# A change to a kernel

A Trainium2 kernel in raw Bass. Each change is traced through the code before it is run; then its result is given, and at the end why.

## The inputs

From the reference program:

~~~python
D_MODEL = 1024
BATCH = 1
SEQ = 256
DEPTH = 1
N_META = 16
BLOCK = 128
PAD_FRONT = BLOCK - N_META
N_HEADS = 8
QK_NOPE = 64
QK_ROPE = 32
V_DIM = 64
Q_LORA = 256
KV_LORA = 128
ROPE_THETA = 10000.0
ATTN_SCALE = (QK_NOPE + QK_ROPE) ** -0.5
ATTN_WIDTH = N_HEADS * V_DIM
CONV_DIM = 512
CONV_GROUPS = 8
CONV_W = 3
MIX_WIDTH = ATTN_WIDTH + CONV_DIM
IN_COLS = Q_LORA + KV_LORA + QK_ROPE + 3 * CONV_DIM
SPLITS = [Q_LORA, Q_LORA + KV_LORA, Q_LORA + KV_LORA + QK_ROPE,
          Q_LORA + KV_LORA + QK_ROPE + CONV_DIM, Q_LORA + KV_LORA + QK_ROPE + 2 * CONV_DIM]
N_GROUPS = 4
EXPERTS_PER_GROUP = 8
N_EXPERTS = N_GROUPS * EXPERTS_PER_GROUP
TOP_K = 2
D_FF = 256
EPS = 1e-6
NEG_INF = -1e30
POOL_WIDTH = 512
POOL_WINDOWS = (2, 4, 8, 16)
N_POOL_GROUPS = len(POOL_WINDOWS)
POOL_GROUP = POOL_WIDTH // N_POOL_GROUPS
N_Q_HEADS = 8
N_KV_HEADS = 2
HEAD_DIM = 64
Q_GROUP = N_Q_HEADS // N_KV_HEADS
Q_WIDTH = N_Q_HEADS * HEAD_DIM
KV_WIDTH = N_KV_HEADS * HEAD_DIM
def setup_inputs(seed=0):
    out = dict(first_inputs(seed))
    for name, value in second_inputs(seed + 1).items():
        if name != "x":
            out[name + "_2"] = value
    return out
def setup_inputs(seed=0):
    import zlib
    import numpy as np
    out = dict(_drawn_inputs(seed))
    spreads = {}
    factors = {'b_group_router': 4.423,
     'b_expert_router': 2.716,
     'norm_mix_2': 3.51,
     'pool_scale_2': 4.219,
     'sink_2': 64.0,
     'norm_ffn_2': 8.0}
    for name, (base, spread) in spreads.items():
        noise = np.random.default_rng([zlib.crc32(name.encode()), seed]).standard_normal(out[name].shape)
        drawn = base * np.exp(spread * noise) if base else spread * noise
        out[name] = __import__('jax').numpy.asarray(drawn.astype(out[name].dtype))
    for name, factor in factors.items():
        out[name] = (out[name] * factor).astype(out[name].dtype)
    return out
~~~

## The kernel

This version passes the check below. Parts that the changes do not touch are left out, as marked.

~~~python
from contextlib import ExitStack
import concourse.bass as bass
from concourse import mybir
F32 = mybir.dt.float32
F32R = mybir.dt.float32r
I32 = mybir.dt.int32
ALU = mybir.AluOpType
ACT = mybir.ActivationFunctionType
AX = mybir.AxisListType
P = 128
D = 1024
DT = D // P
TOK = 256
NT = TOK // P
# ... lines 15 to 26 left out
GROUPS, PER_GROUP, EXPERTS, FF = 4, 8, 32, 256
CAP = 32
PAIRS = PER_GROUP // 4
# ... lines 30 to 39 left out
SLOT = 2048
WORK = 17408
B1 = 17
Q_SLOT = 4
SPLIT1 = 12
MOE_GROUP = PAIRS * Q_SLOTS
B2 = 21
FFN_SLOTS = 3 * F2T // 2
SH_GATE, SH_UP, SH_DOWN = B1 - 3, B1 - 2, B1 - 1
# ... lines 49 to 59 stand in the diff
AGAIN_AT = ASIDE_END + SLOTS
AGAIN_END = AGAIN_AT + AGAIN
ASIDE_FROM = WORK - ASIDE_WORK * SLOT
STREAM = B1 + GROUPS * MOE_GROUP + B2 + FFN_SLOTS
C_ID = 0
C_FREQ = C_ID + P
C_POS = C_FREQ + ROPE // 2
# ... lines 67 to 77 left out
V_GMIX = 0
V_GQ = V_GMIX + DT
# ... lines 80 to 82 left out
V_GCONV = V_GATT + CT
V_GFFN = V_GCONV + CT
V_GMIX2 = V_GFFN + DT
V_GFFN2 = V_GMIX2 + DT
V_PSC = V_GFFN2 + DT
# ... lines 88 to 98 left out
def two_blocks(nc, x, meta, consts, small, gains, positions, stream, out):
    ctx = ExitStack()
    with ctx:
# ... lines 102 to 105 left out
        ring = sb("ring", [P, SLOTS, SLOT])
# ... lines 107 to 110 left out
        extra = sb("extra", [P, EXTRA, SLOT])
        extra_r = nc.alloc_sbuf_tensor_at("extra_r", [P, EXTRA, SLOT], F32R, offset=nc.sbuf_base - 4 * EXTRA * SLOT)
# ... lines 113 to 126 left out
        xh = halved(single[:, rows_at:], NT, D)
        xl = halved(single[:, rows_at + NT * D:], NT, D)
        sel = halved(single[:, rows_at + 2 * NT * D:], NT, PER_GROUP * CAP)
        selT = halved(single[:, rows_at + 2 * NT * D + NT * PER_GROUP * CAP:], PAIRS, TOK)
        assert rows_at + 2 * NT * D + NT * PER_GROUP * CAP + PAIRS * TOK == 3 * SLOT
# ... lines 132 to 139 left out
        def cut(*shape, dt=F32):
            n = 1
            for s in shape:
                n *= s
            a = (work if dt is F32 else work_r)[:, top[0]:top[0] + n]
            top[0] += n
            assert top[0] <= WORK, top
            if len(shape) == 2:
                return a.rearrange("p (a b) -> p a b", b=shape[1])
            return a
        ps = ctx.enter_context(nc.psum_tensor("ps", [P, 8, 512], F32))
# ... lines 151 to 199 left out
        sg_s, hs_tok, hs = (late[:, i * NT * FF:(i + 1) * NT * FF].rearrange("p (a b) -> p a b", b=w)
                            for i, w in enumerate((FF, FF, TOK)))
        sg = cut(FF)
        htok = cut(FF)
        hid = turned_w[:, 2 * SLOT:2 * SLOT + FF].rearrange("p (a b) -> p a b", b=P)
        logit = cut(NT, GROUPS + EXPERTS)
        rankp = cut(NT, EXPERTS)
# ... lines 207 to 212 stand in the diff
        xn2 = cut(NT, D)
        squares_at = top[0]
        at_hi, at_lo = cut(CT, TOK, dt=F32R), cut(CT, TOK, dt=F32R)
        squares = work[:, squares_at:squares_at + NT * D].rearrange("p (a b) -> p a b", b=D)
        yp_hi, yp_lo = cut(4, TOK, dt=F32R), cut(4, TOK, dt=F32R)
        q2T = cut(CT, TOK)
# ... lines 219 to 243 left out
        ssb, msb, rsb = scol(2), scol(2), scol(2)
# ... lines 245 to 256 left out
        const_in, const2_in, gain_in = sem("const_in"), sem("const2_in"), sem("gain_in")
        full = [sem(f"slot_full{i}") for i in range(SLOTS)]
        full2 = [sem(f"slot2_full{i}") for i in range(SLOTS)]
        used, split_used = sem("slots_used"), sem("split_used")
        names = """init ss_done rs_done xn_done turn_ps turn_act turn_dve z_ps z_sb rz_done zn_done kr_done
            conv_ps gc_sb conv_done convg_done mrg_high t3_ps c_sb kr_sb q_ps q_sb kn_ps kn_sb v_ps v_sb qr_done
            qt_ps qt_act qt_dve s_ps pad_done cu_done nm_done e_done p_done pt_ps pt_sb o_ps sq_done ssm_ps msm_done
            rsm_done mix_ps mix_done h1_done xh_done xl_done hst_ps hst_sb lg_ps route_a route_b
            chosen_done rank_ps rounds_done sgu_ps ssg_done hs_done cms_done gmix_done gmoe_done dve_step pool_step sin_in tab_done
            sel_done rank_step st_ps st_sb xg_ps xg_act xg_dve gu_ps sg_done ht_done ht_ps hid_done y_ps yh_done yl_done
# ... lines 267 to 270 left out
        def is_aside(n):
            return ASIDE_AT <= n < ASIDE_END or AGAIN_AT <= n < AGAIN_END
        def aside_number(n):
            return n - ASIDE_AT - 1 if n < ASIDE_END else n - AGAIN_AT
        def ring_number(n):
            return n if n < ASIDE_AT else n - ASIDE if n < AGAIN_AT else n - ASIDE - AGAIN
        def ring_entry(r):
            return r if r < ASIDE_AT else r + ASIDE if r + ASIDE < AGAIN_AT else r + ASIDE + AGAIN
        def home(n):
            if not is_aside(n):
                return ring[:, ring_number(n) % SLOTS, :]
            i = aside_number(n)
            if i < 0:
# ... lines 284 to 291 stand in the diff
            return work[:, at:at + SLOT]
        def slot_ready(eng, n):
            if n == ASIDE_AT:
# ... lines 295 to 302 stand in the diff
                eng.wait_ge(full[ring_number(n) % SLOTS], 16 * (ring_number(n) // SLOTS + 1))
        def count2(n):
            return 16 * (n // SLOTS + 2 + (1 if n % SLOTS < AGAIN else 0))
        def split_slot(k):
            if k < SPLIT1:
                n = k if k < Q_SLOT else k + 2
# ... lines 309 to 316 left out
        def split_high_half(act, k, half):
# ... lines 318 to 323 left out
            act.activation(w_hi[k % HIGHS][:, a], ring[:, place, a], ACT.Copy).then_inc(s["whi_done"], 1)
        def split_low_half(dve, k, half):
# ... lines 326 to 328 left out
            dve.tensor_tensor(ring_r[:, place, a], ring[:, place, a], w_hi[k % HIGHS][:, a].bitcast(F32), ALU.subtract
# ... lines 330 to 335 left out
        def entry_at(n):
            if n < MOE_AT or n > SH_DOWN_AT:
# ... lines 338 to 354 left out
        def attention_out(act, hp):
            act.wait_ge(s["o_ps"], 4 * (hp + 1))
            act.activation(mrg_hi[:, hp, :], ps[:, 6 + hp % 2, 0:TOK], ACT.Copy, scale=vec[:, V_GATT + hp:V_GATT + hp + 1])
            act.activation(sq[:, hp, :], ps[:, 6 + hp % 2, 0:TOK], ACT.Square).then_inc(s["sq_done"], 1)
        def attention_low(dve, hp):
            dve.wait_ge(s["sq_done"], CT + hp + 1)
            dve.scalar_tensor_tensor(mrg_lo[:, hp, :], ps[:, 6 + hp % 2, 0:TOK], vec[:, V_GATT + hp:V_GATT + hp + 1],
                                     mrg_hi[:, hp, :].bitcast(F32), ALU.mult, ALU.subtract).then_inc(s["att_low"], 1)
        def attention2_out(act, hp):
            act.wait_ge(s["o2_ps"], 4 * (hp + 1))
            act.activation(at_hi[:, hp, :], ps[:, 6 + hp % 2, 0:TOK], ACT.Copy).then_inc(s["o2_sb"], 1)
        def attention2_low(dve, hp):
            dve.wait_ge(s["o2_sb"], hp + 1)
            dve.tensor_tensor(at_lo[:, hp, :], ps[:, 6 + hp % 2, 0:TOK], at_hi[:, hp, :].bitcast(F32), ALU.subtract
# ... lines 369 to 371 left out
        def q2_high(act, c):
            act.wait_ge(s["q2_sb"], c + 1)
            for hd in (2 * c, 2 * c + 1):
                rows = q2_rows(hd, 0)
                last = act.activation(q2_split[rows, hd, :], q2T[rows, c, :], ACT.Copy)
            last.then_inc(s["qk_high"], 1)
        def q2_low(dve, c):
            dve.wait_ge(s["qk_high"], c + 1)
            for hd in (2 * c, 2 * c + 1):
                rows = q2_rows(hd, 0)
                last = dve.tensor_tensor(q2_split[q2_rows(hd, 1), hd, :], q2T[rows, c, :], q2_split[rows, hd, :].bitcast(F32),
                                         ALU.subtract)
            last.then_inc(s["qk_low"], 1)
        def k2_high(act, kv):
            act.wait_ge(s["q2_sb"], CT + 1)
            rows = slice(kv * HD, (kv + 1) * HD)
            for other in (kv, 1 - kv):
                act.activation(k2_split[other * HD:(other + 1) * HD, kv, :], k2T[rows, :], ACT.Copy).then_inc(s["qk_high"], 1)
        def k2_low(dve, kv):
# ... lines 391 to 393 left out
            for odd in (kv, 1 - kv):
                to = slice(odd * HD, (odd + 1) * HD)
                last = dve.tensor_tensor(k2_split[to, 2 + 2 * kv + odd, :], k2T[rows, :], k2_split[rows, kv, :].bitcast(F32),
                                         ALU.subtract)
# ... lines 398 to 417 left out
        @block.sync
        def _(sp):
            sp.dma_start(cst[:, 0:C_FIRST], consts[:, 0:C_FIRST]).then_inc(x_in, 16)
            sp.dma_start(h[:, 0, :], x[0:P, :]).then_inc(x_in, 16)
            sp.dma_start(h[:, 1, :], x[P:TOK, :]).then_inc(x1_in, 16)
            for n in range(2):
# ... lines 424 to 431 stand in the diff
                    if n >= AGAIN_AT:
                        sp.wait_ge(used, aside[1] + n - AGAIN_AT + 1)
                    if n == aside[5]:
                        sp.wait_ge(s["conv_done"], CT)
                    if n == aside[4]:
                        sp.wait_ge(s["convg_done"], CT)
                    if n == aside[1]:
                        sp.wait_ge(s["o_ps"], 2 * HEADS)
                    if n == aside[6]:
                        sp.wait_ge(s["mix_ps"], 2 * NT)
                    if n == aside[8]:
                        sp.wait_ge(s["h1_done"], 2 * NT)
                    if n == aside[9]:
# ... lines 445 to 450 stand in the diff
                    sp.dma_start(home(n), stream[entry_at(n)]).then_inc(x1_in if n == aside[0] else full2[aside_number(n)], 16)
                    continue
                gone = ring_entry(ring_number(n) - SLOTS)
                if 0 <= gone < Q_SLOT:
                    sp.wait_ge(split_used, gone + 1)
                elif gone == SPLIT1 + 1:
                    sp.wait_ge(s["mix_ps"], 2 * NT)
                elif Q_SLOT + 2 <= gone < SPLIT1 + 1:
                    sp.wait_ge(split_used, gone - 2 + 1)
                elif gone >= 0:
                    sp.wait_ge(used, gone + 1)
                sp.dma_start(home(n), stream[entry_at(n)]).then_inc(full[ring_number(n) % SLOTS], 16)
            sp.wait_ge(s["rounds_done"], 1)
            rounds = sp.value_load(rounds_i[0:1, 0:1], min_val=1, max_val=ROUNDS)
            with sp.Fori(LOOPED, rounds * GROUPS) as it:
                g = sp.snap(it % GROUPS)
                for k in range(MOE_GROUP):
                    n = B1 + LOOPED * MOE_GROUP + k
                    sp.wait_ge(used, it * MOE_GROUP + (B1 + k - SLOTS + 1))
                    sp.dma_start(home(n), stream[bass.ds(g * MOE_GROUP + B1 + k, 1)].rearrange("a p f -> p (a f)")
                                 ).then_inc(full[ring_number(n) % SLOTS], 16)
            sp.dma_start(gain[:], gains[:, 1, :]).then_inc(gain_in, 16)
            for n in range(B2 + FFN_SLOTS):
                if n < SLOTS:
                    sp.wait_ge(used, rounds * (GROUPS * MOE_GROUP) + (B1 + n - SLOTS + 1))
                else:
                    sp.wait_ge(split_used, SPLIT1 + n - SLOTS + 1)
                sp.dma_start(ring[:, place2(n), :], stream[B1 + GROUPS * MOE_GROUP + n]
                             ).then_inc(full2[n % SLOTS], 16)
            for n in range(2):
                sp.wait_ge(s["y_done"], n + 1)
                sp.dma_start(out[0:P, n * 512:(n + 1) * 512], xn2[:, 0, n * 512:(n + 1) * 512]).then_inc(out_st, 16)
            sp.wait_ge(s["y_left"], 1)
            sp.dma_start(out[P:TOK, 512:D], xn2[:, 1, 512:D]).then_inc(out_st, 16)
            sp.wait_ge(out_st, 16 * 2 * NT)
        @block.scalar
        def _(act):
            act.dma_start(meta_raw, meta).then_inc(x_in, 16)
            act.dma_start(vec[:, 0:V_RB], small[:, 0:V_RB]).then_inc(const_in, 16)
            act.dma_start(pos_i[:], positions).then_inc(const_in, 16)
            act.wait_ge(s["init"], 2)
            act.activation(conv_scale[:, 0:1], conv_scale[:, 0:1], ACT.Copy)
            act.wait_ge(const_in, 32)
            for t in range(DT):
                act.wait_ge(s["turn_ps"], t + 1)
                act.activation(x_hi[:, t, :], ps[:, t, 0:COLS], ACT.Copy,
                               scale=vec[:, V_GMIX + t:V_GMIX + t + 1]).then_inc(s["turn_act"], 1)
# ... lines 498 to 507 left out
            act.wait_ge(s["rs_done"], 1)
            for i, m, _ in TILES:
                act.wait_ge(s["z_ps"], i + 1)
                rs = rsx[0:m, i:i + 1]
                act.activation(zsq[0:m, i, 0:KVL], ps[0:m, i, QL:QL + KVL], ACT.Square, scale=rs, accum_out=ssz[0:m, i:i + 1])
                if i:
                    act.activation(zsq[0:m, i, KVL:KVL + QL], ps[0:m, i, 0:QL], ACT.Square, scale=rs,
                                   accum_out=ssz[0:m, 2 + i:3 + i])
                q0 = 0 if i else QL
                act.activation(zt[0:m, i, q0:ZA], ps[0:m, i, q0:ZA], ACT.Copy, scale=rs).then_inc(s["z_sb"], 1)
            act.wait_ge(s["z_ps"], 4)
            act.activation(rs_row, ps[:, 6, 0:COLS], ACT.Copy).then_inc(s["z_sb"], 1)
# ... lines 520 to 524 left out
            def conv_gate(m):
# ... lines 526 to 528 left out
                act.activation(gct[:, m % 2, 0:TOK + 2], ps[:, conv_bank(m, 0), 0:TOK + 2], ACT.Copy).then_inc(s["gc_sb"], 1)
# ... lines 530 to 536 left out
            for f in range(QL // P):
                act.activation(cqT[:, f, :], ps[:, 1, f * TOK:(f + 1) * TOK], ACT.Copy,
                               scale=vec[:, V_GQ + f:V_GQ + f + 1]).then_inc(s["c_sb"], 1)
            act.wait_ge(s["t3_ps"], 2)
            act.activation(ckvT, ps[:, 2, 0:COLS], ACT.Copy, scale=vec[:, V_GKV:V_GKV + 1]).then_inc(s["c_sb"], 1)
            act.wait_ge(s["t3_ps"], 3)
            act.activation(kT[NOPE:QKD, :, :], ps[NOPE:QKD, 0, 0:COLS].unsqueeze(1).to_broadcast([ROPE, HEADS, COLS]),
                           ACT.Copy).then_inc(s["kr_sb"], 1)
# ... lines 545 to 547 left out
            for i in range(NT):
                act.wait_ge(s["q_ps"], i + 1)
                act.activation(qtok[:, i, :], two_banks(4 + 2 * i)[:, 0:HEADS * QKD], ACT.Copy).then_inc(s["q_sb"], 1)
            act.wait_ge(s["pad_done"], 1)
            for i, m in enumerate((P, P, META)):
                act.wait_ge(s["v_ps"], i + 1)
                act.activation(v1[i][0:m, :].rearrange("p (a j b) -> p a j b", j=3, b=VD)[:, :, 0:3:2, :],
                               ps[0:m, 4 + i, :].rearrange("p (a j b) -> p a j b", j=2, b=VD), ACT.Copy
                               ).then_inc(s["v_sb"], 1)
            for hp in range(0, HEADS // 2, 2):
                act.wait_ge(s["qt_ps"], hp + 1)
                act.activation(qT[0:QKD, 2 * hp:2 * hp + 2, :], ps[0:QKD, qt_bank(hp), :].rearrange("p (a b) -> p a b", b=TOK),
                               ACT.Copy).then_inc(s["qt_act"], 1)
            split_high(act, 7)
            def conv_high(m):
                act.activation(mrg_hi[:, CT + m, :], mrg[:, m, :], ACT.Copy,
                               scale=vec[:, V_GCONV + m:V_GCONV + m + 1]).then_inc(s["mrg_high"], 1)
# ... lines 565 to 589 left out
            for u in range(2 * HEADS + 1):
                if u < 2 * HEADS:
                    nk = META + P if u % 2 == 0 else COLS
                    act.wait_ge(s["nm_done"], u + 1)
                    act.activation(pm1[:, u % 3, 0:nk], pm1[:, u % 3, 0:nk], ACT.Exp, bias=nmx[:, u:u + 1], scale=-1.0,
                                   accum_out=psum_[:, u:u + 1]).then_inc(s["e_done"], 1)
                if u:
# ... lines 597 to 601 left out
                    act.activation(pt1[:, w % 2, 0:full_k], ps[:, 3 + w % 2, 0:full_k], ACT.Copy)
                    act.activation(pt1[0:META, w % 2, full_k:full_k + P], ps[0:META, 3 + w % 2, full_k:full_k + P],
                                   ACT.Copy).then_inc(s["pt_sb"], 1)
                    if FILL <= w < FILL + 4 * NT and (w - FILL) % 2:
                        j = (w - FILL) // 2
                        act.wait_ge(s["cm_ps"], j + 1)
                        act.activation(cmix[:, j, :], ps[:, share_bank(j), :], ACT.Copy).then_inc(s["cm_sb"], 1)
# ... lines 609 to 611 left out
                act.wait_ge(s["mix_done"], 2 * i + 2)
                act.activation(two_banks(2 * i), mix[:, i, :], ACT.Square, accum_out=ssa[:, i:i + 1]).then_inc(s["ss_done"], 1)
            for t in range(DT):
                act.wait_ge(s["turn_ps"], 8 + 2 * (t // 4 + 1))
                act.activation(tT[:, t, 0:P], ps[:, 4 + t // 4, (t % 4) * P:(t % 4 + 1) * P], ACT.Copy,
                               scale=vec[:, V_GFFN + t:V_GFFN + t + 1]).then_inc(s["turn_act"], 1)
            act.wait_ge(s["turn_act"], 8 + DT)
# ... lines 619 to 627 stand in the diff
            act.activation(route[:, 12, 0:NT], route[:, 12, 0:NT], ACT.Exp).then_inc(s["route_b"], 1)
            def shared_silu():
                act.wait_ge(s["sgu_ps"], NT)
                for i in range(NT):
                    act.activation(sg_s[:, i, :], ps[:, 3, i * FF:(i + 1) * FF], ACT.Silu, scale=rsb[:, i:i + 1]
                                   ).then_inc(s["ssg_done"], 1)
            def column_half(n):
# ... lines 635 to 640 left out
            def moe_group(it, first=False, ending=False):
                for t in (0, 1, 4, 5):
                    act.wait_ge(s["xg_ps"], it * (DT // 2) + (t // 2 + 1))
                    act.activation(xg[:, t, :], ps[:, gather_bank(t), (t % 2) * TOK:(t % 2 + 1) * TOK], ACT.Copy,
                                   scale=vec[:, V_GFFN + t:V_GFFN + t + 1]).then_inc(s["xg_act"], 1)
                if first:
                    act.wait_ge(s["rounds_done"], 1)
# ... lines 648 to 654 stand in the diff
                    for n in range(2):
                        act.wait_ge(s["y_ps"], it * (2 * PAIRS) + (2 * p + n + 1))
                        act.activation(yh[:, n * 512:(n + 1) * 512], ps[:, 6 + n, :], ACT.Copy,
                                       scale=wsl[:, p:p + 1]).then_inc(s["yh_done"], 1)
            for g in range(LOOPED):
                moe_group(g, g == 0)
# ... lines 661 to 663 left out
            with act.Fori(LOOPED, final) as it:
                moe_group(it)
# ... lines 666 to 676 left out
            for t in range(DT):
                act.wait_ge(s["turn_ps"], 16 + t + 1)
                act.activation(u_hi[:, t, :], ps[:, t, 0:TOK], ACT.Copy,
                               scale=vec[:, V_GMIX2 + t:V_GMIX2 + t + 1]).then_inc(s["turn_act"], 1)
# ... lines 681 to 685 left out
            act.activation(row2, ps[:, 7, 0:TOK], ACT.Copy).then_inc(s["z2_sb"], 1)
# ... lines 687 to 695 left out
            def values_out():
                act.wait_ge(s["v2_ps"], 1)
                for i in range(NT):
                    for j in (0, 2):
                        last = act.activation(v2[:, i, :].rearrange("p (a j b) -> p a j b", j=3, b=HD)[:, :, j, :],
                                              ps[:, 6, i * P:(i + 1) * P].rearrange("p (a b) -> p a b", b=HD), ACT.Copy,
                                              scale=rsd[:, i:i + 1])
                last.then_inc(s["v2_sb"], 1)
            for u in range(2 * HEADS + 1):
                if u < 2 * HEADS:
                    hd = u // 2
                    act.wait_ge(s["nm2_done"], u + 1)
                    act.activation(pm2[:, u % 3, :], pm2[:, u % 3, :], ACT.Exp, bias=nmx[:, u:u + 1], scale=-1.0,
# ... lines 709 to 711 left out
                if u:
                    w = u - 1
                    act.wait_ge(s["pt2_ps"], w + 1)
                    act.activation(pt2[:, w % 2, :], ps[:, 4 + w % 2, 0:TOK], ACT.Copy).then_inc(s["pt2_sb"], 1)
# ... lines 716 to 723 left out
            for m in range(4):
                act.wait_ge(s["yp_ps"], m + 1)
                act.activation(yp_hi[:, m, :], ps[:, (4, 5, 0, 1)[m], 0:TOK], ACT.Copy,
                               scale=vec[:, V_PSC + m:V_PSC + m + 1]).then_inc(s["yp_sb"], 1)
# ... lines 728 to 730 left out
            for m in range(DT):
# ... lines 732 to 734 left out
                act.activation(mg_hi[:, m, :], gate[:, m, 0:TOK], ACT.Copy).then_inc(s["mg_high"], 1)
# ... lines 736 to 743 left out
            for t in range(DT):
                act.wait_ge(s["turn_ps"], 24 + t + 1)
                act.activation(u_hi[:, t, :], ps[:, turned_bank(t), 0:TOK], ACT.Copy,
                               scale=vec[:, V_GFFN2 + t:V_GFFN2 + t + 1]).then_inc(s["turn_act"], 1)
# ... lines 748 to 753 left out
            for m in range(F2T):
                act.wait_ge(s["f_ps"], m + 1)
                act.activation(fpart[:, m % 2, :].rearrange("p (a b) -> p a b", b=TOK), ffn_banks(m)[:, :, TOK:2 * TOK], ACT.Copy
                               ).then_inc(s["fsg_done"], 1)
                if m == 0:
                    act.wait_ge(s["z2_ps"], 6)
                    act.activation(row2, ps[:, 3, 0:TOK], ACT.Copy).then_inc(s["z2_sb"], 1)
                share_high(m, 0)
                act.wait_ge(s["fh_sum"], 3 * m + 2)
                act.activation(fsg[:, m % 4, :], fsum[:, m % 2, 0:TOK], ACT.Silu).then_inc(s["fsg_done"], 1)
                share_high(m, 1)
                act.wait_ge(s["fh_sum"], 3 * m + 3)
                act.activation(fh_hi[:, m % 4, :], fh[:, m % 4, :], ACT.Copy).then_inc(s["fh_high"], 1)
# ... lines 767 to 771 left out
            def result(i, n):
                act.wait_ge(s["rs_done"], 11 + i + 1)
                a = column_half(n)
                act.wait_ge(s["hg_done"], 2 * i + n + 1)
                act.activation(xn2[:, i, a], xn2[:, i, a], ACT.Copy, scale=rsf[:, i:i + 1]).then_inc(s["y_done"], 1)
# ... lines 777 to 785 left out
        def _(pool):
# ... lines 787 to 802 left out
            rstd(ssx, msx, rsx, D, s["rs_done"])
# ... lines 804 to 832 left out
            for k, (ss, ms, rs) in enumerate(((ssa, msa, rsa), (ssb, msb, rsb))):
                for i in range(NT):
                    pool.wait_ge(s["ss_done"], 1 + NT * k + i + 1)
                    rstd(ss[:, i:i + 1], ms[:, i:i + 1], rs[:, i:i + 1], D, s["rs_done"])
            pool.wait_ge(used, AGAIN_END)
# ... lines 838 to 843 left out
            def rstd_halves(count, ss, ms, ms2, rs):
# ... lines 845 to 849 left out
                power(ms2, rs).then_inc(s["rs_done"], 1)
# ... lines 851 to 858 left out
            for c, w in enumerate(POOL_WINDOWS):
# ... lines 860 to 874 left out
                pool.tensor_tensor(dp[:, c, :], dp[:, c, :], zp[:, c, PAD:PAD + TOK], ALU.subtract).then_inc(s["dp_done"], 1)
# ... lines 876 to 884 left out
        def _(dve):
            steps = [0]
            def link(ins):
                ins.then_inc(s["dve_step"], 1)
                steps[0] += 1
                dve.wait_ge(s["dve_step"], steps[0])
# ... lines 891 to 895 left out
            dve.wait_ge(const_in, 32)
            for t in range(DT):
                dve.wait_ge(s["turn_act"], t + 1)
                dve.scalar_tensor_tensor(x_lo[:, t, :], ps[:, t, 0:COLS], vec[:, V_GMIX + t:V_GMIX + t + 1],
                                         x_hi[:, t, :].bitcast(F32), ALU.mult, ALU.subtract).then_inc(s["turn_dve"], 1)
# ... lines 901 to 921 left out
            dve.wait_ge(s["rs_done"], 1)
# ... lines 923 to 930 left out
            def rope(x1, x2, cos, sin, o1, o2, temps):
# ... lines 932 to 936 left out
                dve.tensor_tensor(o1, a, b, ALU.subtract)
# ... lines 938 to 994 left out
            def conv_low(m):
                dve.wait_ge(s["mrg_high"], m + 1)
                dve.scalar_tensor_tensor(mrg_lo[:, CT + m, :], mrg[:, m, :], vec[:, V_GCONV + m:V_GCONV + m + 1],
                                         mrg_hi[:, CT + m, :].bitcast(F32), ALU.mult, ALU.subtract
# ... lines 999 to 1056 left out
            def added(i):
                dve.wait_ge(s["rs_done"], 1 + i + 1)
# ... lines 1059 to 1080 left out
                return a.unsqueeze(2).to_broadcast([P, NT, w])
            def first_max(x, k, w):
                link(dve.tensor_reduce(rt_(k, 1), x, AX.X, ALU.max))
                for i in range(NT):
                    last = dve.scalar_tensor_tensor(rt_(k + 2, w)[:, i, :], x[:, i, :], rt_(k, 1)[:, i:i + 1],
                                                    cst[:, C_DESC:C_DESC + w], ALU.is_equal, ALU.mult)
                link(last)
# ... lines 1088 to 1095 stand in the diff
                                                ALU.mult, ALU.add)
            link(last)
            gl, el = logit[:, :, 0:GROUPS], logit[:, :, GROUPS:W]
            gmax, group = first_max(gl, 2, GROUPS)
            dve.tensor_tensor(rt_(1, GROUPS), gl, wide(gmax, GROUPS), ALU.subtract).then_inc(s["route_a"], 1)
            link(dve.tensor_scalar(rt_(7, GROUPS), group, BIG, -BIG, ALU.mult, ALU.add))
            em = rt_(8, EXPERTS)
            link(dve.tensor_tensor(em.rearrange("p a (b c) -> p a b c", c=PER_GROUP),
                                   el.rearrange("p a (b c) -> p a b c", c=PER_GROUP),
                                   rt_(7, GROUPS).unsqueeze(3).to_broadcast([P, NT, GROUPS, PER_GROUP]), ALU.add))
            m1, h1 = first_max(em, 13, EXPERTS)
            link(dve.scalar_tensor_tensor(rt_(9, EXPERTS), h1, -2 * BIG, em, ALU.mult, ALU.add))
# ... lines 1108 to 1120 stand in the diff
            def weights_and_rounds():
                dve.wait_ge(s["route_b"], 1)
                link(dve.tensor_reduce(rt_(0, 1), rt_(1, GROUPS), AX.X, ALU.add))
                dve.wait_ge(s["route_b"], 2)
                link(dve.tensor_scalar(rt_(10, 1), rt_(12, 1), 1.0, None, ALU.add))
                link(dve.tensor_tensor(rt_(10, 1), rt_(10, 1), rt_(0, 1), ALU.mult))
                link(dve.reciprocal(rt_(10, 1), rt_(10, 1)))
# ... lines 1128 to 1136 left out
                link(dve.tensor_scalar(cnt[:, 5:6], cnt[:, 4:5], float(GROUPS), -1.0, ALU.mult, ALU.add))
                dve.tensor_copy(rounds_i[:], cnt[:, 4:6]).then_inc(s["rounds_done"], 1)
            def select(ranks):
                for i in range(NT):
                    last = dve.tensor_tensor(
                        halves(sel[:, i, :], CAP), ranks[:, i, :].unsqueeze(2).to_broadcast([P, PER_GROUP, CAP]),
                        cst[:, C_IOTA:C_IOTA + CAP].unsqueeze(1).to_broadcast([P, PER_GROUP, CAP]), ALU.is_equal)
# ... lines 1144 to 1150 stand in the diff
                    dve.wait_ge(s["sgu_ps"], 2 * NT)
                    dve.scalar_tensor_tensor(hs_tok[:, i, :], ps[:, 5, i * FF:(i + 1) * FF], rsb[:, i:i + 1], sg_s[:, i, :],
                                             ALU.mult, ALU.mult).then_inc(s["hs_done"], 1)
            def shared_rows():
                dve.wait_ge(s["hst_ps"], 1)
                dve.tensor_copy(hs, halves(ps[:, 5, :], TOK)).then_inc(s["hst_sb"], 1)
# ... lines 1157 to 1162 left out
            def moe_group(it, ranks=None, ahead=None, first=False, shared=False, ending=False):
                for t in (2, 6):
                    dve.wait_ge(s["xg_ps"], it * (DT // 2) + (t // 2 + 1))
                    dve.tensor_tensor(xg[:, t:t + 2, :], halves(ps[:, gather_bank(t), :], TOK),
                                      vec[:, V_GFFN + t:V_GFFN + t + 2].unsqueeze(2).to_broadcast([P, 2, TOK]),
                                      ALU.mult).then_inc(s["xg_dve"], 1)
# ... lines 1169 to 1187 stand in the diff
                        dve.wait_ge(s["sel_done"], it + 1)
                        dve.tensor_scalar(ranks, ranks, -float(CAP), None, ALU.add).then_inc(s["rank_step"], 1)
                        dve.wait_ge(s["rank_step"], it + 1)
                        select(ahead)
                    for n in range(2):
                        dve.wait_ge(s["yh_done"], it * (2 * PAIRS) + (2 * p + n + 1))
                        dve.scalar_tensor_tensor(yl[:, n * 512:(n + 1) * 512], ps[:, 6 + n, :], wsl[:, p:p + 1],
                                                 yh[:, n * 512:(n + 1) * 512].bitcast(F32), ALU.mult, ALU.subtract
                                                 ).then_inc(s["yl_done"], 1)
# ... lines 1197 to 1202 stand in the diff
            dve.tensor_scalar(nsink, vec[:, V_SINK:V_SINK + HEADS], -1.0, None, ALU.mult)
            with dve.Fori(LOOPED, final) as it:
                g = dve.snap(it % GROUPS)
                after = dve.snap((it + 1) % GROUPS)
                moe_group(it, rankp[:, :, bass.ds(g * PER_GROUP, PER_GROUP)],
                          rankp[:, :, bass.ds(after * PER_GROUP, PER_GROUP)])
# ... lines 1209 to 1214 left out
            for i in range(NT):
                dve.wait_ge(s["rs_done"], 5 + i + 1)
# ... lines 1217 to 1221 left out
            for t in range(DT):
                dve.wait_ge(s["turn_act"], 16 + t + 1)
                dve.scalar_tensor_tensor(u_lo[:, t, :], ps[:, t, 0:TOK], vec[:, V_GMIX2 + t:V_GMIX2 + t + 1],
                                         u_hi[:, t, :].bitcast(F32), ALU.mult, ALU.subtract).then_inc(s["turn_dve"], 1)
            split_low(dve, SPLIT1)
            split_low_half(dve, SPLIT1 + 1, 0)
            for i in range(NT):
                dve.wait_ge(s["rs_done"], 7 + i + 1)
# ... lines 1230 to 1282 left out
            for m in range(4):
                dve.wait_ge(s["yp_sb"], m + 1)
                dve.scalar_tensor_tensor(yp_lo[:, m, :], ps[:, (4, 5, 0, 1)[m], 0:TOK], vec[:, V_PSC + m:V_PSC + m + 1],
                                         yp_hi[:, m, :].bitcast(F32), ALU.mult, ALU.subtract).then_inc(s["yp_low"], 1)
            for m in range(DT):
# ... lines 1288 to 1296 left out
                dve.tensor_tensor(mg_lo[:, m, :], gate[:, m, 0:TOK], mg_hi[:, m, :].bitcast(F32), ALU.subtract
# ... lines 1298 to 1305 left out
            for t in range(DT):
                dve.wait_ge(s["turn_act"], 24 + t + 1)
                dve.scalar_tensor_tensor(u_lo[:, t, :], ps[:, turned_bank(t), 0:TOK], vec[:, V_GFFN2 + t:V_GFFN2 + t + 1],
                                         u_hi[:, t, :].bitcast(F32), ALU.mult, ALU.subtract).then_inc(s["turn_dve"], 1)
            for i in range(NT):
                dve.wait_ge(s["rs_done"], 9 + i + 1)
# ... lines 1312 to 1318 left out
            for m in range(F2T):
# ... lines 1320 to 1332 left out
                dve.tensor_tensor(fh_lo[:, m % 4, :], fh[:, m % 4, :], fh_hi[:, m % 4, :].bitcast(F32), ALU.subtract
# ... lines 1334 to 1344 left out
            dve.wait_ge(s["rs_done"], 11 + NT)
# ... lines 1346 to 1348 left out
        def _(pe):
            def mm(o, lhsT, rhs, start, stop, **kw):
                return pe.matmul(o, lhsT, rhs, start=start, stop=stop, **kw)
# ... lines 1352 to 1466 left out
            for hp in range(HEADS // 2):
                for j in range(2):
                    for i in range(NT):
                        last = turn(ps[0:QKD, qt_bank(hp), j * TOK + i * P:j * TOK + (i + 1) * P],
                                    qtok[:, i, (2 * hp + j) * QKD:(2 * hp + j + 1) * QKD])
                        if hp == j == i == 0:
                            last.then_inc(used, Q_SLOT + 2)
# ... lines 1474 to 1486 left out
            def turn_probs(u):
# ... lines 1488 to 1490 left out
                elif u == 0:
# ... lines 1492 to 1521 left out
            for u in range(2 * HEADS):
# ... lines 1523 to 1532 left out
                elif f == 4 * NT:
# ... lines 1534 to 1568 left out
            for i in range(NT):
# ... lines 1570 to 1580 left out
                for t in range(DT):
# ... lines 1582 to 1588 left out
                    if i == t == 0:
                        last.then_inc(used, B1 - 3 - Q_SLOT - 2)
                last.then_inc(s["lg_ps"], 1)
            def shared_gate(i, some):
                for t in some:
                    last = mm(ps[:, 3, i * FF:(i + 1) * FF], tT[:, t, i * P:(i + 1) * P],
                              home(SH_GATE_AT)[:, t * FF:(t + 1) * FF], i == t == 0, t == DT - 1, skip_group_check=True)
# ... lines 1596 to 1606 left out
            shared_gate(1, range(GATE_AHEAD, DT)).then_inc(used, 1)
            def shared_up(some):
                slot_ready(pe, SH_UP_AT)
                for t in some:
                    for i in range(NT):
                        last = mm(ps[:, 5, i * FF:(i + 1) * FF], tT[:, t, i * P:(i + 1) * P],
                                  home(SH_UP_AT)[:, t * FF:(t + 1) * FF], i == t == 0, t == DT - 1, skip_group_check=True)
                        if t == DT - 1:
                            last.then_inc(s["sgu_ps"], 1)
            def shared_turned():
                pe.wait_ge(s["hs_done"], NT)
                for f in range(FF // P):
# ... lines 1619 to 1621 left out
            def shared_down():
                slot_ready(pe, SH_DOWN_AT)
                pe.wait_ge(s["hst_sb"], 1)
                for i in range(NT):
                    for n in range(2):
                        for f in range(2):
# ... lines 1628 to 1630 left out
                            if i == n == f == 0:
                                last.then_inc(used, 1)
            def moe_group(it, g, moe_slot, freed, first=False, shared=False, ending=False):
                def keep_warm(p):
                    if ending and p == PAIRS - 1:
                        idle_products(ps[:, 5, :], xh[:, 0, 0:P], xh[:, 0, 0:512], 4)
                def split_scatter(p):
                    return ending and p == PAIRS - 1
                pe.wait_ge(s["sel_done"], it + 1)
                if first:
                    pe.wait_ge(s["xh_done"], NT)
                def gather(chunks):
                    for t in chunks:
                        for i in range(NT):
                            begin = mm(ps[:, gather_bank(t), (t % 2) * TOK:(t % 2 + 1) * TOK], xh[:, i, t * P:(t + 1) * P],
                                       sel[:, i, :], t % 2 == i == 0, False, skip_group_check=True)
                    if first and 0 in chunks:
                        pe.wait_ge(s["xl_done"], NT)
                    for t in chunks:
                        for i in range(NT):
                            last = mm(ps[:, gather_bank(t), (t % 2) * TOK:(t % 2 + 1) * TOK], xl[:, i, t * P:(t + 1) * P],
                                      sel[:, i, :], False, i == NT - 1, skip_group_check=True)
                        if t % 2:
                            last.then_inc(s["xg_ps"], 1)
                gather(range(4))
                def places():
                    if first:
                        pe.wait_ge(s["rounds_done"], 1)
                    for p in range(PAIRS):
                        for i in range(NT):
# ... lines 1661 to 1670 stand in the diff
                        pe.wait_ge(s["xg_act"], it * 4 + (t + 1 if t < 2 else t - 1))
                    elif t in (2, 6):
                        pe.wait_ge(s["xg_dve"], it * 2 + (1 if t == 2 else 2))
                def gate_up(p):
                    for t in range(DT):
                        keep_warm(p)
                        w = moe_slot(p * Q_SLOTS + t)
                        if p == 0:
                            if t == 0:
                                pe.wait_ge(s["xg_act"], it * 4 + 2)
                            gathered(t)
                        for e in range(4):
                            last = mm(ps[e * CAP:(e + 1) * CAP, 4, :], xg[:, t, p * P + e * CAP:p * P + (e + 1) * CAP],
                                      w[:, e * 2 * FF:(e + 1) * 2 * FF], t == 0, t == DT - 1)
                            if first and p == t == e == 0:
                                last.then_inc(s["sgu_ps"], 1)
                            if shared and p == e == 0 and t == UP_BEHIND + 1:
                                last.then_inc(freed, 1)
                            if t < DT - 1 and e == 3:
                                last.then_inc(freed, 1)
                        if t in (1, 3) and p == 0:
# ... lines 1692 to 1697 stand in the diff
                            shared_turned()
                    last.then_inc(s["gu_ps"], 1)
                    if shared and p:
                        shared_down()
                def turn_hidden(p):
                    pe.wait_ge(s["ht_done"], it * PAIRS + (p + 1))
                    for j in range(FF // P):
                        last = turn(ps[:, 5, j * P:(j + 1) * P], htok[:, j * P:(j + 1) * P])
# ... lines 1706 to 1708 left out
                def down(p):
                    pe.wait_ge(s["hid_done"], it * PAIRS + (p + 1))
                    for n in range(2):
                        for j in range(FF // P):
# ... lines 1713 to 1724 left out
                def scatter(p, n, tiles=range(NT)):
                    pe.wait_ge(s["yl_done"], it * (2 * PAIRS) + 2 * p + n + 1)
                    if first and p == 0 and n:
                        pe.wait_ge(s["ssg_done"], NT)
                    for i in tiles:
# ... lines 1730 to 1733 left out
                                end.then_inc(freed, 1)
                        if ending and p == PAIRS - 1 and (n or i):
                            end.then_inc(s["moe_done"], 1)
                for p in range(PAIRS):
                    gate_up(p)
                    if p == 0:
# ... lines 1740 to 1746 stand in the diff
            def early_slot(g):
                def ready(k):
                    n = MOE_AT + 1 + g * MOE_GROUP + k
                    if g == SHARED_GROUP:
                        n += (k > UP_BEHIND) + (k > Q_SLOTS + DOWN_BEHIND)
                    slot_ready(pe, n)
                    return home(n)
                return ready
            def moe_slot(it):
                def ready(k):
                    n = B1 - ASIDE - AGAIN + k
                    pe.wait_ge(full[n % SLOTS], it * (16 * MOE_GROUP // SLOTS) + 16 * (n // SLOTS + 1))
                    return ring[:, n % SLOTS, :]
                return ready
            for g in range(LOOPED):
                moe_group(g, g, early_slot(g), used, g == 0, g == SHARED_GROUP)
# ... lines 1763 to 1765 left out
            with pe.Fori(LOOPED, final) as it:
                g = pe.snap(it % GROUPS)
                moe_group(it, g, moe_slot(it), used)
            moe_group(final, GROUPS - 1, moe_slot(final), used, ending=True)
# ... lines 1770 to 1810 left out
            def scores2(u):
# ... lines 1812 to 1816 left out
                elif u == 12:
# ... lines 1818 to 2082 left out
~~~

## The check

Each version is built for the chip and then run in the instruction-level simulator with its race detector on. The run must end, and the outputs must be finite and agree with the reference within bounds. A version can fail by a data race, a semaphore race, a deadlock, NaN or inf, wrong values, a read of memory that it has not written, or a refusal by the build. The simulator fills memory that was never written with NaN and refuses most reads of bytes that still belong to an earlier tile.

## Change 1, to the kernel above

~~~diff
--- before.py
+++ after.py
@@ -49,11 +49,11 @@
 MOE_AT = B1 - 3
 SHARED_GROUP = 1
 SH_GATE_AT = MOE_AT
-UP_BEHIND, TURNED_BEHIND, DOWN_BEHIND = 2, 1, 7
+UP_BEHIND, TURNED_BEHIND, DOWN_BEHIND = 3, 1, 7
 UP_STEP, GATE_AHEAD = 2, 3
 SH_UP_AT = MOE_AT + 1 + SHARED_GROUP * MOE_GROUP + UP_BEHIND + 1
 SH_DOWN_AT = SH_UP_AT + Q_SLOTS + DOWN_BEHIND - UP_BEHIND + 1
-ASIDE, ASIDE_WORK, EXTRA = 12, 6, 2
+ASIDE, ASIDE_WORK, EXTRA = 13, 6, 2
 ASIDE_AT = MOE_AT + SLOTS
 ASIDE_END = ASIDE_AT + ASIDE
 AGAIN = 8
@@ -207,6 +207,7 @@
         comb = cut(NT, EXPERTS)
         chosen = cut(NT, EXPERTS)
         wsl = cut(PAIRS)
+        rsp = cut(PAIRS)
         cnt = cut(EXPERTS)
         assert top[0] <= ASIDE_FROM
         top[0] = 0
@@ -284,8 +285,10 @@
                 return yields[:]
             if n < ASIDE_END and i == AGAIN:
                 return beside[:]
+            if n < ASIDE_END and i == AGAIN + 1:
+                return h[:].rearrange("p a b -> p (a b)")
             if i > AGAIN:
-                return extra[:, i - AGAIN - 1, :]
+                return extra[:, i - AGAIN - 2, :]
             if i in (5, 6):
                 return turned_w[:, (i - 5) * SLOT:(i - 4) * SLOT]
             at = ASIDE_FROM + (i + 1 if i < 5 else 0) * SLOT
@@ -295,8 +298,8 @@
                 eng.wait_ge(x1_in, 32)
             elif n == ASIDE_AT + 1 + AGAIN:
                 eng.wait_ge(x_in, 64)
-            elif ASIDE_END - EXTRA <= n < ASIDE_END:
-                eng.wait_ge(const_in, 64)
+            elif ASIDE_END - EXTRA - 1 <= n < ASIDE_END:
+                eng.wait_ge(const_in, 80)
             elif is_aside(n):
                 eng.wait_ge(full2[aside_number(n)], 16 if n < ASIDE_END else 32)
             else:
@@ -424,8 +427,8 @@
                 sp.dma_start(ring[:, n, 0:4 * ZA], stream[n][:, 0:4 * ZA]).then_inc(full[n], 16)
             sp.dma_start(vec[:, V_RB:], small[:, V_RB:]).then_inc(const2_in, 16)
             aside = range(ASIDE_AT, ASIDE_END)
-            order = [*range(2, 11), *aside[10:], *range(11, MOE_AT + 4), aside[5], aside[4], MOE_AT + 4, MOE_AT + 5, *aside[1:4]]
-            order += [MOE_AT + 6, MOE_AT + 7, *aside[6:8], aside[0], aside[9], aside[8]]
+            order = [*range(2, 11), *aside[11:], *range(11, MOE_AT + 4), aside[5], aside[4], MOE_AT + 4, MOE_AT + 5, *aside[1:4]]
+            order += [MOE_AT + 6, MOE_AT + 7, *aside[6:8], aside[0], aside[9], aside[8], aside[10]]
             order += list(range(ASIDE_END, B1 + LOOPED * MOE_GROUP))
             for n in order:
                 if is_aside(n):
@@ -445,6 +448,8 @@
                         sp.wait_ge(s["gmix_done"], NT)
                         sp.dma_start(home(n), stream[entry_at(n)]).then_inc(x_in, 16)
                         continue
+                    if n == aside[10]:
+                        sp.wait_ge(s["xl_done"], NT)
                     if n in aside[10:]:
                         sp.dma_start(home(n), stream[entry_at(n)]).then_inc(const_in, 16)
                         continue
@@ -619,9 +624,7 @@
             for i in range(NT):
                 act.wait_ge(s["h1_done"], 2 * i + 2)
                 act.activation(two_banks(4 - 2 * i), h[:, i, :], ACT.Square, accum_out=ssb[:, i:i + 1]).then_inc(s["ss_done"], 1)
-            for i in range(NT):
-                act.wait_ge(s["rs_done"], 3 + i + 1)
-                act.activation(xh[:, i, :], h[:, i, :], ACT.Copy, scale=rsb[:, i:i + 1]).then_inc(s["xh_done"], 1)
+                act.activation(xh[:, i, :], h[:, i, :], ACT.Copy).then_inc(s["xh_done"], 1)
             act.wait_ge(s["route_a"], 1)
             act.activation(route[:, 1, 0:NT * GROUPS], route[:, 1, 0:NT * GROUPS], ACT.Exp).then_inc(s["route_b"], 1)
             act.wait_ge(s["route_a"], 2)
@@ -648,7 +651,9 @@
                     shared_silu()
                 for p in range(PAIRS):
                     act.wait_ge(s["gu_ps"], it * PAIRS + (p + 1))
-                    act.activation(sg, ps[:, 4, 0:FF], ACT.Silu).then_inc(s["sg_done"], 1)
+                    if p == 0:
+                        act.wait_ge(s["st_sb"], it * 3 + 1)
+                    act.activation(sg, ps[:, 4, 0:FF], ACT.Silu, scale=rsp[:, p:p + 1]).then_inc(s["sg_done"], 1)
                     act.wait_ge(s["ht_ps"], it * PAIRS + (p + 1))
                     act.activation(hid, ps[:, 5, 0:FF].rearrange("p (a b) -> p a b", b=P), ACT.Copy
                                    ).then_inc(s["hid_done"], 1)
@@ -1088,8 +1093,13 @@
                 link(dve.tensor_reduce(rt_(k + 3, 1), rt_(k + 2, w), AX.X, ALU.max))
                 link(dve.tensor_tensor(rt_(k + 4, w), rt_(k + 2, w), wide(rt_(k + 3, 1), w), ALU.is_equal))
                 return rt_(k, 1), rt_(k + 4, w)
+            def low_rows(i):
+                dve.wait_ge(s["xh_done"], i + 1)
+                dve.tensor_tensor(xl[:, i, :], h[:, i, :], xh[:, i, :].bitcast(F32), ALU.subtract).then_inc(s["xl_done"], 1)
             W = GROUPS + EXPERTS
             for i in range(NT):
+                if i:
+                    low_rows(0)
                 dve.wait_ge(s["lg_ps"], i + 1)
                 dve.wait_ge(s["rs_done"], 3 + i + 1)
                 last = dve.scalar_tensor_tensor(logit[:, i, :], ps[:, i, 0:W], rsb[:, i:i + 1], vec[:, V_RB:V_RB + W],
@@ -1108,13 +1118,9 @@
             m2, h2 = first_max(rt_(9, EXPERTS), 18, EXPERTS)
             dve.tensor_tensor(rt_(12, 1), m2, m1, ALU.subtract).then_inc(s["route_a"], 1)
             dve.tensor_tensor(chosen, h1, h2, ALU.add).then_inc(s["chosen_done"], 1)
-            def low_rows(i):
-                dve.wait_ge(s["xh_done"], i + 1)
-                dve.scalar_tensor_tensor(xl[:, i, :], h[:, i, :], rsb[:, i:i + 1], xh[:, i, :].bitcast(F32),
-                                         ALU.mult, ALU.subtract).then_inc(s["xl_done"], 1)
             dve.wait_ge(s["chosen_done"], 1)
             link(dve.tensor_scalar(rankp[:, :, 0:EXPERTS], chosen, -1e4, 1e4, ALU.mult, ALU.add))
-            low_rows(0)
+            low_rows(1)
             dve.wait_ge(s["rank_ps"], 1)
             link(dve.tensor_tensor(rankp[:, :, 0:EXPERTS], rankp[:, :, 0:EXPERTS], halves(ps[:, 2, 0:NT * EXPERTS], EXPERTS),
                                    ALU.add))
@@ -1144,7 +1150,6 @@
                 last.then_inc(s["sel_done"], 1)
                 return last
             select(rankp[:, :, 0:PER_GROUP])
-            low_rows(1)
             def shared_hidden():
                 for i in range(NT):
                     dve.wait_ge(s["ssg_done"], i + 1)
@@ -1169,19 +1174,24 @@
                 if first:
                     weights_and_rounds()
                 def places():
-                    dve.wait_ge(s["st_ps"], it * 2 + 1)
+                    dve.wait_ge(s["st_ps"], it * 3 + 2)
                     dve.tensor_copy(selT[:, 0:PAIRS, :], halves(ps[:, 6, :], TOK)).then_inc(s["st_sb"], 1)
-                    dve.wait_ge(s["st_ps"], it * 2 + 2)
+                    dve.wait_ge(s["st_ps"], it * 3 + 3)
                     for e in range(4):
                         last = dve.tensor_copy(wsl[e * CAP:(e + 1) * CAP, :], ps[e * CAP:(e + 1) * CAP, 7, e:4 * PAIRS:4])
                     last.then_inc(s["st_sb"], 1)
+                dve.wait_ge(s["st_ps"], it * 3 + 1)
+                dve.tensor_copy(rsp, ps[:, 7, 4 * PAIRS:5 * PAIRS]).then_inc(s["st_sb"], 1)
                 for p in range(PAIRS):
+                    if p == 0:
+                        dve.wait_ge(s["st_sb"], it * 3 + 1)
                     if shared and p == 0:
                         shared_hidden()
                     if shared and p:
                         shared_rows()
                     dve.wait_ge(s["sg_done"], it * PAIRS + (p + 1))
-                    dve.tensor_tensor(htok, sg, ps[:, 4, FF:2 * FF], ALU.mult).then_inc(s["ht_done"], 1)
+                    dve.scalar_tensor_tensor(htok, ps[:, 4, FF:2 * FF], rsp[:, p:p + 1], sg, ALU.mult, ALU.mult
+                                             ).then_inc(s["ht_done"], 1)
                     if p == 0:
                         places()
                     if p == 0 and ahead is not None:
@@ -1197,6 +1207,10 @@
             for g in range(LOOPED):
                 moe_group(g, rankp[:, :, g * PER_GROUP:(g + 1) * PER_GROUP],
                           rankp[:, :, (g + 1) * PER_GROUP:(g + 2) * PER_GROUP], g == 0, g == SHARED_GROUP)
+            dve.wait_ge(used, ASIDE_AT + 10 + 1)
+            for i in range(NT):
+                last = dve.tensor_tensor(h[:, i, :], xh[:, i, :].bitcast(F32), xl[:, i, :].bitcast(F32), ALU.add)
+            link(last)
             dve.wait_ge(s["rounds_done"], 1)
             rounds = dve.value_load(rounds_i[0:1, 0:1], min_val=1, max_val=ROUNDS)
             final = dve.value_load(rounds_i[0:1, 1:2], min_val=GROUPS - 1, max_val=GROUPS * ROUNDS - 1)
@@ -1661,10 +1675,17 @@
                             last = turn(ps[:, 6, p * TOK + i * P:p * TOK + (i + 1) * P],
                                         sel[:, i, p * P:(p + 1) * P].bitcast(F32))
                     last.then_inc(s["st_ps"], 1)
+                    pe.wait_ge(s["st_sb"], it * 3 + 1)
                     for p in range(PAIRS):
                         for i in range(NT):
                             last = mm(ps[:, 7, 4 * p:4 * p + 4], sel[:, i, p * P:(p + 1) * P].bitcast(F32),
                                       comb[:, i, bass.ds(g * PER_GROUP + 4 * p, 4)], i == 0, i == NT - 1)
+                    last.then_inc(s["st_ps"], 1)
+                def place_scales():
+                    for p in range(PAIRS):
+                        for i in range(NT):
+                            last = mm(ps[:, 7, 4 * PAIRS + p:4 * PAIRS + p + 1], sel[:, i, p * P:(p + 1) * P].bitcast(F32),
+                                      rsb[:, i:i + 1], i == 0, i == NT - 1)
                     last.then_inc(s["st_ps"], 1)
                 def gathered(t):
                     if t in (0, 1, 4, 5):
@@ -1692,6 +1713,8 @@
                             gather((t + 3, t + 4))
                         if t == 1 and p:
                             scatter(p - 1, 1)
+                        if t == DT - 2 and p == 0:
+                            place_scales()
                         if shared and p == 0 and UP_BEHIND <= t < UP_BEHIND + DT // UP_STEP:
                             shared_up(range((t - UP_BEHIND) * UP_STEP, (t - UP_BEHIND + 1) * UP_STEP))
                         if shared and p and t == TURNED_BEHIND:
@@ -1740,7 +1763,7 @@
                         places()
                     turn_hidden(p)
                     if p == 0:
-                        pe.wait_ge(s["st_sb"], it * 2 + 2)
+                        pe.wait_ge(s["st_sb"], it * 3 + 3)
                     down(p)
                     scatter(p, 0, (1,) if split_scatter(p) else range(NT))
                 scatter(PAIRS - 1, 1)
~~~

### Trace

1. The hunks in order.
- Constants: `UP_BEHIND` 2→3, `ASIDE` 12→13. The entry numbers derived from them move, except `SH_DOWN_AT`.
- `rsp = cut(PAIRS)`: two more columns of `work`.
- `home`: aside number 9 becomes `h`; `extra` is shifted by one.
- `slot_ready`: the last three asides wait for `const_in` 80.
- `order`: `aside[11:]` early, `aside[10]` last, behind `xl_done` NT.
- Act: `xh` is an unscaled copy made inside the square loop; its `rs_done` waits are gone.
- Act: `Silu` takes `scale=rsp`, after `st_sb` it*3+1.
- DVE: `low_rows` is a plain subtract, issued earlier.
- DVE: `st_ps`/`st_sb` go from two to three per group; `rsp` is copied from bank 7; `htok` uses `rsp`; `h` is rebuilt after the early groups.
- PE: `place_scales` in bank 7, columns 8 and 9; new `st_sb` waits.

2. Entry numbers. The definitions of `SLOTS`, `LOOPED` and `Q_SLOTS` are left out. `home`, `count2` and the pair layout fit SLOTS 8 and Q_SLOTS 12. `early_slot` adds shared entries only for group 1, and the loop starts at B1+LOOPED*24, so LOOPED is 2. ASIDE_AT = 22, ASIDE_END = 35, AGAIN_AT = 43, AGAIN_END = 51. SH_UP_AT = 14+1+24+3+1 = 43; SH_DOWN_AT = 43+12+7-3+1 = 60. Group 1 reads 39+k: k=3→42, k=4→44, k=19→59, k=20→61. The gaps 43 and 60 are exactly the shared entries.

3. Does ring reuse follow? Entry 35 has ring number 22, gone 14, wait used 15. Entry 51 has ring number 30, gone ring 22, entry 35. Entry 58 gives 42. Entry 59 gives ring 30, where 30+13 is not below 43, so entry 51. The first looped entry 65 has ring number 44, matching `B1 - ASIDE - AGAIN + k` = -4 plus 48. Its count is 2*48+16*(-1+1) = 96 = 16*(44//8+1). The loop wait is used 2*24+17-8+1 = 58, the end of entry 57. `place2` is left out, so its use of ASIDE is not visible.

4. Homes. Aside number = n-23: entry 31 is 8 (`beside`), entry 32 is 9 (`h`), 33 and 34 are 10 and 11, giving `extra` 0 and 1. AGAIN numbers stop at 7, so they never take the `h` branch. `h` is 2*1024 = 2048 columns, one SLOT. It is viewed two-dimensionally like the other homes.

5. Could `const_in` 80 be met early? The two Act DMAs give 32, entries 33 and 34 give 64, entry 32 gives 80. It is the complete total, so partial increments cannot satisfy it. Could entries 33 and 34 satisfy the early wait for 32? They stand behind ring entries 8 to 10, whose wait on `split_used` 1 precedes them on SP, the same position as before. The start of that split chain is in omitted lines.

6. Who still reads `h` when entry 32 lands? SP waits `xl_done` 2. `low_rows(1)` follows the `lg_ps` waits, hence the transposes that feed `tT`. It waits `xh_done` 2, which Act raises after both squares. All printed readers precede the DMA. SP reaches this wait after ring entries 14 to 21 were issued; nothing leading to `xl_done` needs entry 35, so no cycle forms.

7. Is `xh` written too early? Row 0 is now written after `h1_done` 2 rather than 4. DVE may still be adding row 1, reading `gmix`. Does `xh[:,0]` overlap it? `xh` lies in `single`, some of whose other uses are left out. `aside[8]`, a slot of `work`, is the one held for `h1_done` 2*NT, which suggests `gmix` is there. Act has already waited `mix_done` for both rows, so the mixing products have finished reading their weights. The printed lines give no overlap, but this rests partly on omitted ones.

8. Removed `rs_done` waits on Act. `shared_silu` still reads `rsb`. In the first group Act waits `rounds_done` before it; DVE raises that after waiting `rs_done` 4 and 5 for the logits. Ordered through DVE. PE reads `rsb` in `place_scales`; `sel_done` comes after those same waits.

9. `low_rows(0)` now sits before the second logit. It waits `xh_done` 1, which needs neither logit. `low_rows(1)` precedes the rank add. Both subtract `xh` from `h` while `h` is intact, and `first` on PE still waits for `xl_done` NT.

10. Bank 7 in group it. `gather_bank` is left out; two gathers are staged, at t=1 and t=3. At t=6, `gathered(6)` waits `xg_dve` it*2+2, after DVE read chunks 6 and 7; t=5 waited `xg_act` it*4+4. So every gathered bank is drained before `place_scales`. Banks 4 and 5 have open groups, but the zero region is one bank according to the Trainium skill's PSUM page, so start flags in bank 7 leave them alone. The two column groups there run one after the other.

11. Semaphores, it=0: `st_ps` 1 scales, `st_sb` 1 `rsp`, `st_ps` 2 turns in bank 6, PE waits `st_sb` 1 before rewriting bank 7, `st_ps` 3, then `st_sb` 2 and 3, and PE waits 3 before `down`. For it=1 the numbers are 4, 5, 6. DVE reaches the scale wait after its gather copies and, in the first group, `weights_and_rounds`; PE needs nothing later from DVE before t=6. No deadlock.

12. Shared up: t=3,4,5,6 takes chunks 0-1 to 6-7, so `sgu_ps` completes at t=6, before `gu_ps`. The `used` step for entry 43 comes at t=4, before its last read at t=6. Who reuses those bytes? No later AGAIN entry; Pool waits used 51, reached only after k=10. In-order matmul completion closes that.

13. `rsp` lifetime. DVE copies it, waits its own `st_sb`, then uses it as scalar; the Vector page's stale-scalar warning is answered by that wait. Act waits the same count. Rewriting in group it+1 follows `sg_done` it*2+2 for Act, and `ht_done` through PE to `st_ps` for DVE's own read. `scalar_tensor_tensor` has one PSUM tensor, one SBUF tensor and an SBUF pointer: legal.

14. Values. Gathering h and multiplying by the gain, then scaling gate and up by the slot's rsb, equals the former product. An empty slot gets rsp 0, Silu(0) = 0, htok 0: finite. The one-hot `sel` delivers rsb in fp32.

15. Rebuilding `h`. DVE waits used 33; entry 32 is group 0, k=17, and PE waited for its DMA before reading. The add of `xh` and `xl` gives h up to the rounding of the low part. `link` waits before anything later. `xh` and `xl` are not rewritten in the groups. No printed line reads `h` between the DMA and this point.

16. Space: the full `cut` total cannot be formed; growth is two columns against the assert at 5120.

17. Weighing: no printed access fails. The riskiest new access is the weight DMA over `h`, closed by `sp.wait_ge(s["xl_done"], NT)` and, on the way back, `dve.wait_ge(used, ASIDE_AT + 10 + 1)`. Remaining doubt lies in the hidden `place2` and in the aliases of `single`. The version is expected to pass.

Verdict before the run: it passes the check (chance of passing: 82 in 100).

### Result

The version passed the check.

## Why change 1 passed

A near version failed with a data race:

~~~text
RaceCondition: Single-core race (core 0)
WRITE(ring) without proper synchronization with prior op READ(ring) which is PE instruction #908, but this WRITE is only synchronized with PE instructions through #895. The current op is SDMA packets on HWDGE queue of SP (qSPDynamicHW) engines 0,1,2,3,4,5,6,7,8,9,10,11,12,13,14,15 (#62 on engine 0).
Prior Instruction I-4324 :  PE Matmult out=[dt.float32@ps_set+2816:[[4096, 128], [1, 256]]] in=[dt.float32@ring_set+10752:[[16384, 128], [1, 256]], dt.float32@work_54_set+640:[[17408, 128], [1, 128]]] start_tensor_calc=False stop_tensor_calc=False tile_size=(128, 128) tile_position=(0, 0) 
[cut]
~~~

From that version to this one:

~~~diff
--- before.py
+++ after.py
@@ -50,5 +50,5 @@
 SHARED_GROUP = 1
 SH_GATE_AT = MOE_AT
-UP_BEHIND, TURNED_BEHIND, DOWN_BEHIND = 2, 1, 7
+UP_BEHIND, TURNED_BEHIND, DOWN_BEHIND = 3, 1, 7
 UP_STEP, GATE_AHEAD = 2, 3
 SH_UP_AT = MOE_AT + 1 + SHARED_GROUP * MOE_GROUP + UP_BEHIND + 1
~~~

The riskiest point is the shared up-weight's early release. `if shared and p == e == 0 and t == UP_BEHIND + 1` increments `freed` after only the first of four `shared_up` calls.

In the near version `UP_BEHIND` is 2, so `SH_UP_AT` = 14+1+24+2+1 = 42, while `ASIDE` 13 puts `AGAIN_AT` at 43. Entry 42 is then a ring entry: 42-13 = 29, place 5. The message fits: ring offset 10752 = 5*2048+512 is place 5, chunk 2; ps offset 2816 is bank 5, column 256; work offset 640 is chunk 2, token tile 1. That product runs after the t=3 increment. The increment brings `used` to 43, the count that SP awaits before it sends entry 58 into place 5, while PE has reads of entry 42 still to come.

With `UP_BEHIND` 3, `SH_UP_AT` = 43 = `AGAIN_AT`, so `home` gives a slot of `work`. Entry 42 becomes k=3, whose `used` 43 comes at t=3, e=3, after its last product. No printed DMA refills the home of entry 43. In the kernel before the change, `ASIDE` 12 and `UP_BEHIND` 2 both gave 42, the same protection.

The deciding rule is from the code: `used` n+1 must follow the last read of a ring entry n.

On a chip. No chip run of this version is shown, and a pass in the simulator leaves that open.

The trace in hindsight. The forecast was right. Step 12 decided it: it saw that the `used` step comes at t=4 before the last read at t=6, and asked who reuses those bytes. Steps 2 and 4 supply `SH_UP_AT` = 43 in an aside home. Steps 2 and 3 rested on inferred SLOTS 8, Q_SLOTS 12 and LOOPED 2; the message's place 5 agrees with 29 % 8. Step 7 (`single` aliases), step 10 (`gather_bank`), step 5 (the start of the split chain) and `place2` rested on left-out lines; the pass settles them for the simulator only.

To carry over. When the number of entries held outside a ring changes, recompute which entries fall back into the ring, and check that any entry released before its last read still has a home that no DMA refills.
